# Finer-grained streaming of the first expert weight matrix: gate chunk split into two loads, with a matching release semaphore and wait counts

A Trainium2 kernel in raw Bass, reviewed for correctness before it was run.

## The reference

~~~python
import jax, jax.numpy as jnp
from jax import lax
import numpy as np
D_MODEL = 1024
BATCH = 1
SEQ = 256
DEPTH = 1
DEC_BATCH = 8
DEC_SEQ = 8
PAST_LEN = 2048
PAGE_SIZE = 128
HEAD_DIM = 64
N_Q_HEADS = 8
N_KV_HEADS = 2
GROUP = N_Q_HEADS // N_KV_HEADS
ATTN_WIDTH = N_Q_HEADS * HEAD_DIM
KV_WIDTH = N_KV_HEADS * HEAD_DIM
WINDOW = 128
ROPE_THETA = 500000.0
ROPE_DIM = HEAD_DIM // 4
CONV_WIDTH = D_MODEL - ATTN_WIDTH
CONV_K = 31
MIX_WIDTH = ATTN_WIDTH + CONV_WIDTH
IN_WIDTH = ATTN_WIDTH + 2 * KV_WIDTH + 2 * CONV_WIDTH
N_EXPERTS = 32
TOP_K = 4
D_FF = D_MODEL
SWIGLU_LIMIT = 7.0
SWIGLU_ALPHA = 1.702
MOE_BLOCK = 256
RMS_EPS = 1e-5
LN_EPS = 1e-5
kernel_name = "hymba_swa_sink_conformer_conv_moe_step"
def rms_norm(x, g):
    xf = x.astype(jnp.float32)
    y = xf * lax.rsqrt(jnp.mean(xf * xf, axis=-1, keepdims=True) + RMS_EPS)
    return (y * g.astype(jnp.float32)).astype(x.dtype)
def layer_norm(x, g, b):
    xf = x.astype(jnp.float32)
    mu = jnp.mean(xf, axis=-1, keepdims=True)
    xc = xf - mu
    var = jnp.mean(xc * xc, axis=-1, keepdims=True)
    y = xc * lax.rsqrt(var + LN_EPS) * g.astype(jnp.float32) + b.astype(jnp.float32)
    return y.astype(x.dtype)
def partial_rotary(x, pos):
    half = ROPE_DIM // 2
    inv_freq = jnp.power(jnp.float32(ROPE_THETA), -jnp.arange(half, dtype=jnp.float32) * 2.0 / ROPE_DIM)
    ang = pos.astype(jnp.float32)[:, None] * inv_freq[None, :]
    cos = jnp.cos(ang)[:, None, :]
    sin = jnp.sin(ang)[:, None, :]
    xr = x[..., :ROPE_DIM].astype(jnp.float32)
    x1, x2 = xr[..., :half], xr[..., half:]
    rot = jnp.concatenate([x1 * cos - x2 * sin, x2 * cos + x1 * sin], axis=-1).astype(x.dtype)
    return jnp.concatenate([rot, x[..., ROPE_DIM:]], axis=-1)
def banded_sink_attention(q, k, v, q_pos, k_pos, sinks):
    scale = HEAD_DIM ** -0.5
    s = jnp.einsum('nbqhgd,nbkhd->nbhgqk', q.astype(jnp.float32), k.astype(jnp.float32)) * scale
    diff = q_pos[:, :, None] - k_pos[:, None, :]
    valid = (diff >= 0) & (diff < WINDOW) & (k_pos >= 0)[:, None, :]
    s = jnp.where(valid[None, :, None, None], s, -jnp.inf)
    sink = sinks.astype(jnp.float32).reshape(N_KV_HEADS, GROUP)[:, :, None, None]
    m = jnp.maximum(jnp.max(s, axis=-1, keepdims=True), sink)
    p = jnp.exp(s - m)
    p = p / (jnp.sum(p, axis=-1, keepdims=True) + jnp.exp(sink - m))
    o = jnp.einsum('nbhgqk,nbkhd->nbqhgd', p, v.astype(jnp.float32))
    return o.astype(v.dtype)
def prompt_window_attention(q, k, v, sinks):
    N, S = q.shape[0], q.shape[1]
    NB = S // WINDOW
    qb = q.reshape(N, NB, WINDOW, N_KV_HEADS, GROUP, HEAD_DIM)
    kb = k.reshape(N, NB, WINDOW, N_KV_HEADS, HEAD_DIM)
    vb = v.reshape(N, NB, WINDOW, N_KV_HEADS, HEAD_DIM)
    prev = lambda t: jnp.concatenate([jnp.zeros_like(t[:, :1]), t[:, :-1]], axis=1)
    kc = jnp.concatenate([prev(kb), kb], axis=2)
    vc = jnp.concatenate([prev(vb), vb], axis=2)
    base = jnp.arange(NB, dtype=jnp.int32)[:, None] * WINDOW
    q_pos = base + jnp.arange(WINDOW, dtype=jnp.int32)[None, :]
    k_pos = base - WINDOW + jnp.arange(2 * WINDOW, dtype=jnp.int32)[None, :]
    o = banded_sink_attention(qb, kc, vc, q_pos, k_pos, sinks)
    return o.reshape(N, S, ATTN_WIDTH)
def sample_window_attention(q, k, v, k_buf, v_buf, sinks):
    N, T = q.shape[0], q.shape[1]
    kc = jnp.concatenate([k_buf, k], axis=1)
    vc = jnp.concatenate([v_buf, v], axis=1)
    q_pos = PAST_LEN + jnp.arange(T, dtype=jnp.int32)[None, :]
    k_pos = PAST_LEN - WINDOW + jnp.arange(WINDOW + T, dtype=jnp.int32)[None, :]
    o = banded_sink_attention(q.reshape(N, 1, T, N_KV_HEADS, GROUP, HEAD_DIM),
                              kc[:, None], vc[:, None], q_pos, k_pos, sinks)
    return o.reshape(N, T, ATTN_WIDTH), kc[:, -WINDOW:], vc[:, -WINDOW:]
def conformer_conv(u, gate, ctx, w, b, ln_g, ln_b):
    a = u * jax.nn.sigmoid(gate)
    padded = jnp.concatenate([ctx.astype(a.dtype), a], axis=1)
    y = lax.conv_general_dilated(padded, w[:, None, :], window_strides=(1,), padding='VALID',
                                 dimension_numbers=('NWC', 'WIO', 'NWC'),
                                 feature_group_count=CONV_WIDTH) + b
    y = jax.nn.silu(layer_norm(y, ln_g, ln_b))
    return y, padded[:, -(CONV_K - 1):]
def clamped_swiglu(h):
    x_glu = jnp.minimum(h[..., :D_FF], SWIGLU_LIMIT)
    x_lin = jnp.clip(h[..., D_FF:], -SWIGLU_LIMIT, SWIGLU_LIMIT)
    return x_glu * jax.nn.sigmoid(SWIGLU_ALPHA * x_glu) * (x_lin + 1.0)
def moe(x, router_w, router_b, w1, b1, w2, b2):
    T = x.shape[0]
    logits = (x @ router_w + router_b).astype(jnp.float32)
    top_vals, top_idx = lax.top_k(logits, TOP_K)
    gates = jax.nn.softmax(top_vals, axis=-1).astype(x.dtype)
    A = T * TOP_K
    e_flat = top_idx.reshape(A)
    tok_flat = jnp.arange(A, dtype=jnp.int32) // TOP_K
    g_flat = gates.reshape(A)
    order = jnp.argsort(e_flat)
    e_sorted = e_flat[order]
    counts = jnp.bincount(e_flat, length=N_EXPERTS)
    starts = jnp.cumsum(counts) - counts
    padded = (counts + MOE_BLOCK - 1) // MOE_BLOCK * MOE_BLOCK
    pad_ends = jnp.cumsum(padded)
    pad_starts = pad_ends - padded
    dest = pad_starts[e_sorted] + jnp.arange(A, dtype=jnp.int32) - starts[e_sorted]
    n_blocks = -(-(A + N_EXPERTS * (MOE_BLOCK - 1)) // MOE_BLOCK)
    P = n_blocks * MOE_BLOCK
    row_tok = jnp.full((P,), T, dtype=jnp.int32).at[dest].set(tok_flat[order])
    row_gate = jnp.zeros((P,), dtype=x.dtype).at[dest].set(g_flat[order])
    blk_exp = jnp.minimum(jnp.searchsorted(pad_ends, jnp.arange(n_blocks, dtype=jnp.int32) * MOE_BLOCK,
                                           side='right'), N_EXPERTS - 1).astype(jnp.int32)
    x_pad = jnp.concatenate([x, jnp.zeros((1, x.shape[1]), x.dtype)], axis=0)
    def run_block(args):
        tok, e = args
        h = x_pad[tok] @ w1[e] + b1[e]
        return clamped_swiglu(h) @ w2[e] + b2[e]
    out = lax.map(run_block, (row_tok.reshape(n_blocks, MOE_BLOCK), blk_exp))
    out = out.reshape(P, -1) * row_gate[:, None]
    return jnp.zeros((T + 1, x.shape[1]), x.dtype).at[row_tok].add(out)[:T]
def split_in(z):
    N, S = z.shape[0], z.shape[1]
    k0 = ATTN_WIDTH
    v0 = k0 + KV_WIDTH
    u0 = v0 + KV_WIDTH
    g0 = u0 + CONV_WIDTH
    q = z[..., :k0].reshape(N, S, N_Q_HEADS, HEAD_DIM)
    k = z[..., k0:v0].reshape(N, S, N_KV_HEADS, HEAD_DIM)
    v = z[..., v0:u0].reshape(N, S, N_KV_HEADS, HEAD_DIM)
    return q, k, v, z[..., u0:g0], z[..., g0:]
def setup_inputs(seed: int = 0) -> dict:
    key = jax.random.key(seed)
    ks = jax.random.split(key, 24)
    f32 = jnp.float32
    nrm = lambda k, shape, s: jax.random.normal(k, shape, f32) * s
    return {
        "x_prompt": nrm(ks[0], (BATCH, SEQ, D_MODEL), 1.0),
        "x_sample": nrm(ks[1], (DEC_BATCH, DEC_SEQ, D_MODEL), 1.0),
        "cache_k": nrm(ks[2], (DEPTH, DEC_BATCH, WINDOW, N_KV_HEADS, HEAD_DIM), 1.0),
        "cache_v": nrm(ks[3], (DEPTH, DEC_BATCH, WINDOW, N_KV_HEADS, HEAD_DIM), 1.0),
        "state_conv": nrm(ks[4], (DEPTH, DEC_BATCH, CONV_K - 1, CONV_WIDTH), 0.5),
        "attn_norm_g": 1.0 + nrm(ks[5], (DEPTH, D_MODEL), 0.01),
        "w_in": nrm(ks[6], (DEPTH, D_MODEL, IN_WIDTH), D_MODEL ** -0.5),
        "attn_sinks": nrm(ks[7], (DEPTH, N_Q_HEADS), 0.5),
        "conv_w": nrm(ks[8], (DEPTH, CONV_K, CONV_WIDTH), CONV_K ** -0.5),
        "conv_b": nrm(ks[9], (DEPTH, CONV_WIDTH), 0.01),
        "conv_ln_g": 1.0 + nrm(ks[10], (DEPTH, CONV_WIDTH), 0.01),
        "conv_ln_b": nrm(ks[11], (DEPTH, CONV_WIDTH), 0.01),
        "w_out": nrm(ks[12], (DEPTH, MIX_WIDTH, D_MODEL), MIX_WIDTH ** -0.5),
        "ffn_norm_g": 1.0 + nrm(ks[13], (DEPTH, D_MODEL), 0.01),
        "router_w": nrm(ks[14], (DEPTH, D_MODEL, N_EXPERTS), D_MODEL ** -0.5),
        "router_b": nrm(ks[15], (DEPTH, N_EXPERTS), 0.01),
        "w1": nrm(ks[16], (DEPTH, N_EXPERTS, D_MODEL, 2 * D_FF), D_MODEL ** -0.5),
        "b1": nrm(ks[17], (DEPTH, N_EXPERTS, 2 * D_FF), 0.01),
        "w2": nrm(ks[18], (DEPTH, N_EXPERTS, D_FF, D_MODEL), D_FF ** -0.5),
        "b2": nrm(ks[19], (DEPTH, N_EXPERTS, D_MODEL), 0.01),
        "final_norm_g": 1.0 + nrm(ks[20], (D_MODEL,), 0.01),
    }
def reference(x_prompt, x_sample, cache_k, cache_v, state_conv, attn_norm_g, w_in, attn_sinks,
              conv_w, conv_b, conv_ln_g, conv_ln_b, w_out, ffn_norm_g, router_w, router_b,
              w1, b1, w2, b2, final_norm_g):
    xp, xs = x_prompt, x_sample
    Bp, Sp = xp.shape[0], xp.shape[1]
    Bs, Ss = xs.shape[0], xs.shape[1]
    pos_p = jnp.arange(Sp, dtype=jnp.int32)
    pos_s = PAST_LEN + jnp.arange(Ss, dtype=jnp.int32)
    kp_l, vp_l, cp_l, ks_l, vs_l, cs_l = [], [], [], [], [], []
    for l in range(DEPTH):
        qp, kp, vp, up, gp = split_in(rms_norm(xp, attn_norm_g[l]) @ w_in[l])
        qs, ks_, vs_, us, gs = split_in(rms_norm(xs, attn_norm_g[l]) @ w_in[l])
        qp, kp = partial_rotary(qp, pos_p), partial_rotary(kp, pos_p)
        qs, ks_ = partial_rotary(qs, pos_s), partial_rotary(ks_, pos_s)
        att_p = prompt_window_attention(qp, kp, vp, attn_sinks[l])
        att_s, nk_s, nv_s = sample_window_attention(qs, ks_, vs_, cache_k[l], cache_v[l], attn_sinks[l])
        zero_ctx = jnp.zeros((Bp, CONV_K - 1, CONV_WIDTH), up.dtype)
        cv_p, nc_p = conformer_conv(up, gp, zero_ctx, conv_w[l], conv_b[l], conv_ln_g[l], conv_ln_b[l])
        cv_s, nc_s = conformer_conv(us, gs, state_conv[l], conv_w[l], conv_b[l], conv_ln_g[l], conv_ln_b[l])
        xp = xp + jnp.concatenate([att_p, cv_p], axis=-1) @ w_out[l]
        xs = xs + jnp.concatenate([att_s, cv_s], axis=-1) @ w_out[l]
        kp_l.append(kp[:, -WINDOW:]); vp_l.append(vp[:, -WINDOW:]); cp_l.append(nc_p)
        ks_l.append(nk_s); vs_l.append(nv_s); cs_l.append(nc_s)
        hf = jnp.concatenate([rms_norm(xp, ffn_norm_g[l]).reshape(Bp * Sp, D_MODEL),
                              rms_norm(xs, ffn_norm_g[l]).reshape(Bs * Ss, D_MODEL)], axis=0)
        mo = moe(hf, router_w[l], router_b[l], w1[l], b1[l], w2[l], b2[l])
        xp = xp + mo[:Bp * Sp].reshape(Bp, Sp, D_MODEL)
        xs = xs + mo[Bp * Sp:].reshape(Bs, Ss, D_MODEL)
    y_prompt = rms_norm(xp, final_norm_g)
    y_sample = rms_norm(xs, final_norm_g)
    return (y_prompt, y_sample, jnp.stack(kp_l), jnp.stack(vp_l), jnp.stack(cp_l),
            jnp.stack(ks_l), jnp.stack(vs_l), jnp.stack(cs_l))
_drawn_inputs = setup_inputs
def setup_inputs(seed=0):
    import zlib
    import numpy as np
    out = dict(_drawn_inputs(seed))
    spreads = {}
    factors = {'attn_sinks': 8.0, 'b1': 8.0, 'b2': 8.0, 'final_norm_g': 5.882}
    for name, (base, spread) in spreads.items():
        noise = np.random.default_rng([zlib.crc32(name.encode()), seed]).standard_normal(out[name].shape)
        drawn = base * np.exp(spread * noise) if base else spread * noise
        out[name] = __import__('jax').numpy.asarray(drawn.astype(out[name].dtype))
    for name, factor in factors.items():
        out[name] = (out[name] * factor).astype(out[name].dtype)
    return out
~~~

## The kernel before

This version passed the check below.

Parts that the change does not touch are left out, as marked.

~~~python
from contextlib import ExitStack
import concourse.bass as bass
from concourse import mybir
F32 = mybir.dt.float32
U32 = mybir.dt.uint32
I32 = mybir.dt.int32
ALU = mybir.AluOpType
ACT = mybir.ActivationFunctionType
AX = mybir.AxisListType
P = 128
D = 1024
KD = D // P
NT = 3
TOK = 320
TPAD = NT * P
PROMPT = 256
NB = 8
NS = 8
W = 128
HD = 64
G = 4
CW = 512
CJ = CW // P
TAPS = 31
CTX = TAPS - 1
TAP3 = 25
E = 32
F = 1024
FT = F // P
SLOTS = 64
TOPK = 4
XB = 4
MAXB = 54
TRASH = 2 * TOK
EPS = 1e-5
LIMIT = 7.0
ALPHA = 1.702
C_ID, C_UP, C_ONE, C_ROT, C_IS = 0, 128, 256, 384, 512
C_IM = 640
C_IE = C_IM + MAXB
C_TK = C_IE + E
C_PAD = C_TK + NT
C_S1 = C_PAD + NT
C_S2 = C_S1 + 1
C_SG = C_S2 + 1
C_N = C_SG + G
A_COS, A_SIN = 0, TOK
A_CK = 2 * TOK
A_SK = A_CK + NT * 8
A_MP = A_SK + NT * 8
A_MS = A_MP + 2 * W
A_N = A_MS + 2 * 192
OUTS = 2 * (1 + NB) + 1 + NB
GROUPS = [(0, 4, 128, 0, 0), (1, 4, 128, 512, 1), (0, 4, 256, 1024, 2), (1, 4, 256, 2048, 4),
          (0, 2, 192, 3072, 6), (1, 2, 192, 3584, 7)]
def tables():
    import numpy as np
    c = np.zeros((P, C_N), np.float32)
    p = np.arange(P)
    c[:, C_ID:C_ID + P] = np.eye(P)
    c[:, C_UP:C_UP + P] = p[:, None] < p[None, :]
    c[:, C_ONE:C_ONE + P] = 1
    for o in (0, HD):
        for i in range(8):
            c[o + 8 + i, C_ROT + o + i] = -1
            c[o + i, C_ROT + o + 8 + i] = 1
    c[:, C_IS:C_IS + P] = p[None, :] % SLOTS
    c[:, C_IM:C_IM + MAXB] = np.arange(MAXB)[None, :]
    c[:, C_IE:C_IE + E] = np.arange(E)[None, :]
    tok = np.arange(NT)[None, :] * P + p[:, None]
    c[:, C_TK:C_TK + NT] = tok + 1
    c[:, C_PAD:C_PAD + NT] = np.where(tok < TOK, 0, -1000)
    half = p // SLOTS
    c[:, C_S1] = TRASH + p - half + 2
    c[:, C_S2] = half - 2
    c[:, C_SG:C_SG + G] = (p[:, None] // NS) % G == np.arange(G)[None, :]
    a = np.zeros((P, A_N), np.float32)
    pos = np.concatenate([np.arange(PROMPT), np.tile(2048 + np.arange(NS), NB)]).astype(np.float32)
# ... lines 79 to 101 left out
def hybrid_step(nc, x_prompt, x_sample, cache_k, cache_v, state_conv, attn_norm_g, w_in, attn_sinks,
# ... lines 103 to 105 left out
    with ExitStack() as ctx:
        def sb(name, shape, dt=F32):
            return ctx.enter_context(nc.sbuf_tensor(name, shape, dt))
        def sem(name):
            return ctx.enter_context(nc.semaphore(name))
        def bc(ap, n):
            return ap.unsqueeze(len(ap.shape)).to_broadcast([*ap.shape, n])
        WA = sb("WA", [P, 16384])
        WB = sb("WB", [P, 16384])
# ... lines 115 to 139 left out
        SALL = c3
        C = sb("C", [P, C_N])
        ident = C[:, C_ID:C_ID + P]
        ones = C[:, C_ONE:C_ONE + P]
        X = sb("X", [P, NT, D])
        XT = sb("XT", [P, KD, TPAD])
        mixT = XT
        M1 = sb("M1", [P, 2752])
        A = M1[:, 0:A_N]
# ... lines 149 to 151 left out
        H = [M1[:, 0:1024], M1[:, 1024:2048]]
# ... lines 153 to 162 left out
        GT = M1[0:E, 2112:2112 + TPAD]
# ... lines 164 to 202 left out
        ysb = XTf[:, 0:512]
        swi = XTf[:, 512:1024]
        act_h = XTf[:, 1024:1536]
        hT = XTf[:, 1536:2048].rearrange("p (s h t) -> p s h t", s=4, h=2)
        sel = XTf[:, 2048:2304].rearrange("p (q s) -> p q s", q=4)
        fin = WA[:, 0:3072].rearrange("p (i n) -> p i n", i=NT)
        junk = WA[:, 6144:9216].rearrange("p (i n) -> p i n", i=NT)
        gfin = WA[:, 4096:5120]
        b2_sb = WA[0:E, 5120:6144]
        PS = ctx.enter_context(nc.psum_tensor("PS", [P, 8, 512], F32))
        KVP = PS[:, 0:2, :].rearrange("p b n -> p (b n)")[:, 0:768].rearrange("p (i n) -> p i n", i=NT)
        consts_in, aconsts_in, x_in, rows_in = sem("consts_in"), sem("aconsts_in"), sem("x_in"), sem("rows_in")
        caches_in, late_in = sem("caches_in"), sem("late_in")
        ug_in = [sem("ug_in0"), sem("ug_in1")]
        kv_in, q_in, wout_in, wout2_in = (sem(n) for n in ("kv_in", "q_in", "wout_in", "wout2_in"))
        w1_in = [[sem(f"w1_in{u}{c}") for c in range(4)] for u in range(2)]
        w2_in = [sem("w2_in0"), sem("w2_in1")]
        tail_in = sem("tail_in")
        fin_in = [sem(f"fin_in{i}") for i in range(NT)]
        out_done, new_out, acc_init, y_out = sem("out_done"), sem("new_out"), sem("acc_init"), sem("y_out")
        h_out = [sem(f"h_out{i}") for i in range(NT)]
        names = ("pads early_tp par_ok st_ok pad_ok ssq_ok var_ok std_ok xn_ok xt_tp xt_v xt_a ug_done sg_ok a_ok "
                 "conv_prod conv_add part_ok conv_ok kv_done kv_ok q_done q_ok rot_done rq_ok qT_ok krot_ok kT_tp kT_ok kc_tp kc_ok s_done s_evac nm_ok "
                 "exp_ok p_ok pt_done pt_ok pt_ok2 o_done o_ok ln1 xc_ok sq_ok ln2 lnv_ok lns_ok z_ok mixc_ok "
                 "ct_tp ct_ok op_done x2_ok ssq2_ok var2_ok std2_ok h_ok h_tp hT_ok hT_used lg_done lgs_ok d_ok ge_ok m_ok g_ok rk_done an_ok "
                 "ohm_ok rhs_ok route_ok tab_done tab_ok gt_tp gt_ok vec act pool").split()
        S = {n: sem(n) for n in names}
        xg_ready, pool_step, xtp_ready, xT_ready = sem("xg_ready"), sem("pool_step"), sem("xtp_ready"), sem("xT_ready")
        gate_half = sem("gate_half")
        gate_done, lin_done, g_ready, sig_ready = sem("gate_done"), sem("lin_done"), sem("g_ready"), sem("sig_ready")
        h_ready, htp_ready, hT_ready = sem("h_ready"), sem("htp_ready"), sem("hT_ready")
        sel_ready, yp_ready, y_ready, y_free, added = sem("sel_ready"), sem("yp_ready"), sem("y_ready"), sem("y_free"), sem("added")
        b1_in, vstep, turn, all_added, b2_in = (sem(n) for n in ("b1_in", "vstep", "turn", "all_added", "b2_in"))
        turned = sem("turned")
        fsum, fssq, fvar, fstd, b2_done, y_ok = sem("fsum"), sem("fssq"), sem("fvar"), sem("fstd"), sem("b2_done"), sem("y_ok")
        w1_v = w1.rearrange("l e (k p) n -> p (l e) k n", p=P)
        w2_v = w2.rearrange("l e (k p) n -> p (l e) k n", p=P)
        win_v = w_in[0].rearrange("(k p) n -> p k n", p=P)
        acc_t = acc_dram.rearrange("(i p h) n -> p i (h n)", p=P, h=2)
        nk_sv = nk_s[0].rearrange("b w h d -> b w (h d)")
        nv_sv = nv_s[0].rearrange("b w h d -> b w (h d)")
        def load_w1(eng, u, e, chunks=range(4)):
            for c in chunks:
                k0, n0 = 4 * (c % 2), F * (c // 2)
                src = w1_v[:, e, k0:k0 + 4, n0:n0 + F] if isinstance(e, int) else \
                    w1_v[:, bass.ds(e, 1), k0:k0 + 4, n0:n0 + F].rearrange("p o k n -> p (o k) n")
                eng.dma_start(w1buf[u][:, c], src).then_inc(w1_in[u][c], 16)
        def load_w2(eng, e):
            for c in range(2):
                src = w2_v[:, e, 4 * c:4 * c + 4, :] if isinstance(e, int) else \
                    w2_v[:, bass.ds(e, 1), 4 * c:4 * c + 4, :].rearrange("p o k n -> p (o k) n")
                eng.dma_start(w2buf[:, 4 * c:4 * c + 4, :], src).then_inc(w2_in[c], 16)
        rows = [(par_rows[0:8, :], attn_norm_g[0].rearrange("(k p) -> k p", p=P)),
                (par_rows[8:16, :], ffn_norm_g[0].rearrange("(k p) -> k p", p=P)),
                (par_rows[16:20, :], conv_b[0].rearrange("(k p) -> k p", p=P)),
                (par_rows[20:24, :], conv_ln_g[0].rearrange("(k p) -> k p", p=P)),
                (par_rows[24:28, :], conv_ln_b[0].rearrange("(k p) -> k p", p=P)),
                (cw_rows, conv_w[0]),
                (st_rows, state_conv[0].rearrange("b t n -> (b t) n").rearrange("(q p) n -> p q n", q=2))]
        def Hs(i):
            return H[i % 2]
        PT_ORDER = [(0, 0), (1, 0), (2, 0), (2, 1), (3, 0), (3, 1), (4, 0), (5, 0)]
        PT_BANK = [0, 1, 6, 7, 6, 7, 6, 7]
        PT_N = len(PT_ORDER)
        def pt_moves(n):
            g, kb = PT_ORDER[n]
            o, b = GROUPS[g][3], PT_BANK[n]
            if g < 4:
                return [(SALL[:, o + 512 * kb:o + 512 * kb + 512], PS[:, b, :])]
            return [(SALL[:, o:o + 256], PS[:, b, 0:256]), (SALL[0:64, o + 256:o + 512], PS[0:64, b, 256:512])]
        def turned_p(eng, copy, n):
            eng.wait_ge(S["pt_done"], n + 2 if n in (2, 4) else n + 1)
            for dst, src in pt_moves(n):
                last = copy(dst, src)
            return last
        OB = [(2, 3), (4, 5)]
        BB = [(1, 2), (4, 5), (6, 7)]
        block = ctx.enter_context(nc.Block())
        @block.sync
        def _(sp):
            sp.dma_start(X[:, 0:2, :], x_prompt[0].rearrange("(i p) n -> p i n", p=P)).then_inc(x_in, 16)
            sp.dma_start(X[0:64, 2, :], x_sample.rearrange("b t n -> (b t) n")).then_inc(x_in, 16)
            for dst, src in rows:
                sp.dma_start(dst, src).then_inc(rows_in, 16)
            for n in range(2):
                for o in (768, 1280):
                    o += 256 * n
                    sp.dma_start(win[:, :, o:o + 256], win_v[:, :, o:o + 256]).then_inc(ug_in[n], 16)
            sp.dma_start(win[:, :, 512:768], win_v[:, :, 512:768]).then_inc(kv_in, 16)
            sp.dma_start(win[:, :, 0:512], win_v[:, :, 0:512]).then_inc(q_in, 16)
            sp.dma_start(A, aconsts).then_inc(aconsts_in, 16)
            sp.dma_start(ck_rows, cache_k[0].rearrange("b w h d -> w b (h d)")).then_inc(caches_in, 16)
            sp.dma_start(cv_rows, cache_v[0].rearrange("b w h d -> w b (h d)")).then_inc(caches_in, 16)
            sp.dma_start(sinks8, attn_sinks[0].partition_broadcast(P)).then_inc(caches_in, 16)
            sp.dma_start(rw[:, :, :], router_w[0].rearrange("(k p) e -> p k e", p=P)).then_inc(late_in, 16)
            sp.dma_start(rb[:, :], router_b[0].partition_broadcast(P)).then_inc(late_in, 16)
            sp.dma_start(b1q[:, :], b1[0].rearrange("e (q n) -> (e q) n", n=512)).then_inc(b1_in, 16)
            load_w1(sp, 0, 0, range(2))
            sp.dma_start(wout[:, G:KD, :], w_out[0, 512:1024, :].rearrange("(j p) n -> p j n", p=P)).then_inc(wout2_in, 16)
            sp.wait_ge(S["conv_ok"], CJ)
            sp.wait_ge(S["ct_tp"], 2)
            for h in range(2):
                sp.dma_start(wout[64 * h:64 * h + 64, 0:G, :],
                             w_out[0, 256 * h:256 * h + 256, :].rearrange("(g d) n -> d g n", g=G)).then_inc(wout_in, 16)
            sp.wait_ge(S["q_done"], 4)
            load_w1(sp, 1, 1, range(3))
            sp.wait_ge(S["krot_ok"], 1)
            for n, (dst_p, dst_s) in enumerate(((nk_p, nk_sv), (nv_p, nv_sv))):
                sp.dma_start(dst_p[0, 0].rearrange("w h d -> w (h d)"), kv[:, 1, P * n:P * n + P]).then_inc(new_out, 16)
                for b in range(NB):
                    sp.dma_start(dst_s[b, W - NS:W, :], kv[NS * b:NS * b + NS, 2, P * n:P * n + P]).then_inc(new_out, 16)
            sp.wait_ge(S["ct_ok"], 2)
            sp.dma_start(nc_p[0, 0], ct_out[0:CTX, 0:512]).then_inc(new_out, 16)
            for b in range(NB):
                sp.dma_start(nc_s[0, b, CTX - NS:CTX, :], ct_out[NS * b:NS * b + NS, 512:1024]).then_inc(new_out, 16)
            sp.wait_ge(S["o_done"], 6)
            sp.wait_ge(S["mixc_ok"], CJ)
            load_w1(sp, 0, 0, range(2, 4))
            load_w1(sp, 1, 1, range(3, 4))
            sp.wait_ge(S["op_done"], NT)
            load_w2(sp, 0)
            sp.wait_ge(S["tab_ok"], 6)
            with sp.Fori(0, E // 2 - 2) as i:
                for u in range(2):
                    end = sp.value_load(cnt_i[0:1, bass.ds(2 * i + (E + u + 1), 1)], min_val=1, max_val=MAXB - 2)
                    sp.wait_ge(gate_half, end)
                    load_w1(sp, u, 2 * i + u + 2, [0])
                    sp.wait_ge(gate_done, end)
                    load_w1(sp, u, 2 * i + u + 2, [1])
                    sp.wait_ge(lin_done, end)
                    load_w1(sp, u, 2 * i + u + 2, range(2, 4))
                    sp.wait_ge(yp_ready, end)
                    load_w2(sp, 2 * i + u + 1)
            for e in range(E - 4, E - 1):
                end = sp.value_load(cnt_i[0:1, E + e + 1:E + e + 2], min_val=1, max_val=MAXB - 2)
                if e < E - 2:
                    sp.wait_ge(gate_half, end)
                    load_w1(sp, e % 2, e + 2, [0])
                    sp.wait_ge(gate_done, end)
                    load_w1(sp, e % 2, e + 2, [1])
                if e == E - 3:
                    sp.wait_ge(yp_ready, end)
                    load_w2(sp, e + 1)
                if e < E - 2:
                    sp.wait_ge(lin_done, end)
                    load_w1(sp, e % 2, e + 2, range(2, 4))
                if e == E - 4:
                    sp.wait_ge(yp_ready, end)
                    load_w2(sp, e + 1)
            sp.wait_ge(lin_done, end)
            sp.wait_ge(yp_ready, end)
            load_w2(sp, E - 1)
            sp.dma_start(gfin, final_norm_g.partition_broadcast(P)).then_inc(tail_in, 16)
            sp.dma_start(b2_sb, b2[0]).then_inc(b2_in, 16)
            sp.wait_ge(all_added, 1)
            for i in range(NT):
                sp.dma_start(fin[:, i, :], acc_t[:, i, :]).then_inc(fin_in[i], 16)
            for i in range(NT):
                sp.wait_ge(y_ok, i + 1)
                if i < 2:
                    sp.dma_start(y_prompt[0, P * i:P * i + P, :], fin[:, i, :]).then_inc(y_out, 16)
                else:
                    sp.dma_start(y_sample.rearrange("b t n -> (b t) n"), fin[0:64, i, :]).then_inc(y_out, 16)
            sp.wait_ge(y_out, 16 * NT)
        @block.scalar
        def _(act):
            step = [0]
            def own(ins):
                step[0] += 1
                ins.then_inc(S["act"], 1)
                act.wait_ge(S["act"], step[0])
            act.dma_start(C[:, :], consts).then_inc(consts_in, 16)
            for i in range(NT):
# ... lines 376 to 391 left out
            for k in range(1, KD, 2):
                act.wait_ge(S["xt_tp"], k + 1)
                act.activation(XT[:, k, :], PS[:, k, 0:TPAD], ACT.Copy, scale=par[:, k:k + 1]).then_inc(S["xt_a"], 1)
            def products(n0, n1):
                for n in range(n0, n1):
                    j, t = (1, n) if n < TAPS else (CJ - 1, TAP3 + n - TAPS)
                    first = n in (0, TAPS)
                    dst = prod[:, n % 3, :] if not first else part3 if n else yc[:, 1, :]
                    if n == TAPS:
                        act.wait_ge(S["a_ok"], CJ)
                    if n > 3:
                        act.wait_ge(S["conv_add"], n - 3 - (n - 3 >= TAPS))
                    for d, a in ((dst[:, 0:PROMPT], aP[:, j, t:t + PROMPT]),
                                 (dst[:, PROMPT:TOK].rearrange("p (b t) -> p b t", b=NB), aS[:, j, :, t:t + NS])):
                        if n == 0:
                            last = act.activation(d, a, ACT.Identity, scale=cwT[:, 1, t:t + 1], bias=par[:, 17:18])
                        else:
                            last = act.activation(d, a, ACT.Copy, scale=cwT[:, j, t:t + 1])
                    last.then_inc(S["conv_prod"], 1)
# ... lines 411 to 448 left out
            act.wait_ge(S["conv_add"], 2 * TAPS - TAP3 - 2)
            act.wait_ge(S["ct_tp"], 1)
            act.copy(ct_out[0:CTX, 0:512], PS[0:CTX, 6, :]).then_inc(S["ct_ok"], 1)
            act.wait_ge(S["ct_tp"], 2)
            act.copy(ct_out[0:64, 512:1024], PS[0:64, 5, :]).then_inc(S["ct_ok"], 1)
            for j in range(CJ):
                act.wait_ge(S["z_ok"], j + 1)
# ... lines 456 to 467 left out
            for i in range(NT):
                act.wait_ge(S["x2_ok"], 2 * i + 2)
                act.activation(junk2, X[:, i, :], ACT.Square, accum_out=ssq[:, i:i + 1]).then_inc(S["ssq2_ok"], 1)
                act.wait_ge(S["var2_ok"], i + 1)
                act.activation(std[:, i:i + 1], var[:, i:i + 1], ACT.Sqrt).then_inc(S["std2_ok"], 1)
            act.wait_ge(S["d_ok"], 1)
            act.activation(ge, ge, ACT.Exp).then_inc(S["ge_ok"], 1)
            act.wait_ge(S["ohm_ok"], 1)
            for i in range(NT):
# ... lines 477 to 482 left out
            with act.Fori(0, total) as m:
# ... lines 484 to 490 left out
                act.wait_ge(yp_ready, m + 1)
                act.activation(ysb, PS[:, 3, :], ACT.Copy, scale=wtab[:, bass.ds(m, 1)]).then_inc(y_ready, 1)
            for i in range(NT + 1):
                if i < NT:
# ... lines 495 to 500 left out
        def _(pe):
# ... lines 502 to 506 left out
            def router(i):
                pe.wait_ge(S["x2_ok"], 2 * i + 2)
                pair = [6, 7]
                if i:
                    pe.wait_ge(S["hT_ok"], i)
                for k in range(KD):
                    last = nc.tensor.transpose(PS[:, pair[k // 4], P * (k % 4):P * (k % 4) + P], X[:, i, P * k:P * k + P], ident)
                last.then_inc(S["h_tp"], 1)
                keep_clock(1)
                pe.wait_ge(S["hT_ok"], i + 1)
                for k in range(KD):
                    last = nc.tensor.matmul(PS[:, 1, E * i:E * i + E], hTr[:, k, :], rw[:, k, :], start=(k == 0), stop=(k == KD - 1))
                last.then_inc(S["lg_done"], 1)
            def turn_x():
                for k in range(KD):
# ... lines 522 to 585 left out
            for j in range(CJ):
                last = tp(PS[0:CTX, 6, P * j:P * j + P], aP[:, j, PROMPT:PROMPT + CTX], ident)
            last.then_inc(S["ct_tp"], 1)
            pe.wait_ge(S["qT_ok"], G)
            pe.wait_ge(S["an_ok"], CJ)
            for j in range(CJ):
                last = tp(PS[0:64, 5, P * j:P * j + P], a_new[:, j, :], ident)
            last.then_inc(S["ct_tp"], 1)
            pe.wait_ge(S["xc_ok"], CJ)
            for j in range(CJ):
# ... lines 596 to 601 left out
            for n, (h, R, K, o, bank) in enumerate(GROUPS):
                hp = slice(64 * h, 64 * h + 64)
                if n == 3:
                    pe.wait_ge(S["ct_ok"], 2)
                if n < 4:
                    blk = n // 2
# ... lines 608 to 623 left out
            def turn_p(n):
# ... lines 625 to 627 left out
                if n < 4:
                    pe.wait_ge(S["s_evac"], n + 1 if n < 2 else n + 3)
                elif n < 6:
                    pe.wait_ge(S["pt_ok"], n - 3)
# ... lines 632 to 642 left out
            def wait_turned(n):
                if n in (2, 3):
                    pe.wait_ge(S["pt_ok"], n - 1)
                else:
                    pe.wait_ge(S["pt_ok2"], n + 1 if n < 2 else n - 1)
            def values(n, bank, first_kb, last_kb):
                g, kb = PT_ORDER[n]
# ... lines 650 to 652 left out
                return mm(PS[hp, bank, :], kv[:, kb, P + 64 * h:P + 64 * h + 64], SALL[:, o + 512 * kb:o + 512 * kb + 512],
                          start=first_kb, stop=last_kb)
            def out_projection(i, ks, ns=range(2)):
                for n in ns:
                    for k in ks:
# ... lines 658 to 701 left out
            for i in range(NT):
                if i < 2:
                    last = out_projection(i, range(G))
                else:
                    for k in range(KD):
                        for n in range(2):
                            last = mm(PS[64 * n:64 * n + 64, 0, :], mixT[:, k, PROMPT:TOK], wout[:, k, 512 * n:512 * n + 512],
                                      start=(k == 0), stop=(k == KD - 1))
                last.then_inc(S["op_done"], 1)
                if i >= 1:
                    router(i - 1)
            router(NT - 1)
            pe.wait_ge(S["m_ok"], 1)
            mm(PS[:, 0, 0:E * (NT + 1)], ones, cum[:, :, :].rearrange("p i e -> p (i e)"), start=True, stop=False, skip_group_check=True)
            last = mm(PS[:, 0, 0:E * NT], C[:, C_UP:C_UP + P], Mm[:, :, :].rearrange("p i e -> p (i e)"), start=False, stop=True,
                      skip_group_check=True)
            last.then_inc(S["rk_done"], 1)
            keep_clock(8)
            pe.wait_ge(S["route_ok"], 1)
# ... lines 721 to 726 left out
            last.then_inc(S["tab_done"], 1)
            pe.wait_ge(S["g_ok"], 1)
            for i in range(NT):
                last = tp(PS[0:E, 5, P * i:P * i + P], Gg[:, i, :], ident)
            last.then_inc(S["gt_tp"], 1)
            keep_clock(6)
            pe.wait_ge(S["tab_ok"], 6)
            pe.wait_ge(xg_ready, 16)
            turn_x()
            with pe.Fori(0, E // 2) as i:
                for u in range(2):
                    nblk = pe.value_load(cnt_i[0:1, bass.ds(2 * i + u, 1)], min_val=1, max_val=XB + 1)
                    at = pe.value_load(cnt_i[0:1, bass.ds(E + 2 * i + u, 1)], min_val=0, max_val=MAXB - 3)
                    with pe.Fori(0, nblk) as b:
                        m = at + b
                        pe.wait_ge(xT_ready, m + 1)
                        pe.wait_ge(sel_ready, 2 * i + u + 1)
                        for s, done in ((0, gate_done), (1, lin_done)):
                            if s:
                                pe.wait_ge(xg_ready, 16 * m + 32)
                                pe.sem_inc(turned, 1)
                                turn_x()
                            for n in range(2):
                                mm(PS[64 * n:64 * n + 64, 1 + s, :], sel[:, 2 * s + n, :], b1q[:, :], start=True, stop=False)
                            for k in range(KD):
                                c = 2 * s + k // 4
                                if k % 4 == 0:
                                    pe.wait_ge(w1_in[u][c], 16 * i + 16)
                                for n in range(2):
                                    last = mm(PS[64 * n:64 * n + 64, 1 + s, :], xTe[:, SLOTS * k:SLOTS * k + SLOTS],
                                              w1buf[u][:, c, k % 4, 512 * n:512 * n + 512], start=False, stop=(k == KD - 1))
                                if s == 0 and k == 3:
                                    last.then_inc(gate_half, 1)
                            last.then_inc(done, 1)
                        for c in range(2):
                            pe.wait_ge(h_ready, 2 * m + c + 1)
                            for s in range(2):
                                o = P * (2 * c + s)
                                last = tp(PS[:, 4 + c, P * s:P * s + P], act_h[:, o:o + P], ident)
                            last.then_inc(htp_ready, 1)
                        for c in range(2):
                            pe.wait_ge(w2_in[c], 16 * (2 * i + u) + 16)
                        for s in range(4):
                            if s % 2 == 0:
                                pe.wait_ge(hT_ready, 2 * m + s // 2 + 1)
                            for h in range(2):
                                for n in range(2):
                                    last = mm(PS[64 * n:64 * n + 64, 3, :], hT[:, s, h, :], w2buf[:, 4 * h + s, 512 * n:512 * n + 512],
                                              start=(s == 0 and h == 0), stop=(s == 3 and h == 1))
                        last.then_inc(yp_ready, 1)
            pe.wait_ge(S["gt_ok"], 1)
            pe.wait_ge(b2_in, 16)
            for i in range(NT):
                for n in range(2):
                    last = mm(PS[:, BB[i][n], :], GT[:, P * i:P * i + P], b2_sb[:, 512 * n:512 * n + 512], start=True, stop=True)
                last.then_inc(b2_done, 1)
        @block.vector
        def _(dve):
            v = nc.vector
            step = [0]
            def own(ins):
                step[0] += 1
                ins.then_inc(S["vec"], 1)
                dve.wait_ge(S["vec"], step[0])
            v.memset(X[64:128, 2, :], 0.0).then_inc(S["pads"], 1)
            v.memset(aP[:, :, 0:CTX], 0.0).then_inc(S["pad_ok"], 1)
# ... lines 793 to 812 left out
            for j in (0, 2, 3):
                dve.wait_ge(S["a_ok"], j + 1)
                taps = TAP3 if j == CJ - 1 else TAPS
                for t in range(taps):
                    pin, sin = aP[:, j, t:t + PROMPT], aS[:, j, :, t:t + NS]
# ... lines 818 to 822 left out
                    else:
                        last = t == TAPS - 1
                        dve.wait_ge(S["vec"], step[0] - 1)
                        v.scalar_tensor_tensor(yc[:, j, 0:PROMPT], pin, w, yc[:, j, 0:PROMPT], ALU.mult, ALU.add)\
                            .then_inc(S["vec"], 1)
                        dve.wait_ge(S["vec"], step[0])
                        v.scalar_tensor_tensor(ys[:, j], sin, w, ys[:, j], ALU.mult, ALU.add)\
                            .then_inc(S["conv_ok"] if last else S["vec"], 1)
                        if last:
                            step[0] -= 1
# ... lines 833 to 835 left out
                    if j == 2 and t == 12:
                        gated(3)
            dve.wait_ge(S["vec"], step[0])
            dve.wait_ge(S["part_ok"], 1)
            v.tensor_tensor(yc[:, CJ - 1, :], yc[:, CJ - 1, :], part3, ALU.add).then_inc(S["conv_ok"], 1)
# ... lines 841 to 860 left out
            def scores(g):
# ... lines 862 to 867 left out
                else:
                    src = PS[:, bank, 0:R * K].rearrange("p (r k) -> p r k", r=R)
                    mask = A[:, A_MS:A_MS + 384].rearrange("p (r k) -> p r k", r=2)
                v.tensor_tensor(s, src, mask, ALU.add).then_inc(S["s_evac"], 1)
                dve.wait_ge(S["s_evac"], g + 1)
                own(v.tensor_reduce(mx[:, g, 0:R], s, AX.X, ALU.max))
# ... lines 874 to 900 left out
            def top(i):
                dve.wait_ge(S["lg_done"], i + 1)
                own(v.scalar_tensor_tensor(lg[:, i, :], PS[:, 1, E * i:E * i + E], rstd[:, i:i + 1], rb[:, :], ALU.mult, ALU.add))
                own(v.max(v8[:, i, :], lg[:, i, :]))
                v.max_index(i8[:, i, :], v8[:, i, :], lg[:, i, :]).then_inc(S["vec"], 1)
                step[0] += 1
            def finish_rows(i):
                for n in range(2):
                    x = X[:, i, 512 * n:512 * n + 512] if i < 2 else X[0:64, i, 512 * n:512 * n + 512]
                    v.tensor_tensor(x, PS[:, OB[i][n], :] if i < 2 else PS[64 * n:64 * n + 64, 0, :], x, ALU.add)\
                        .then_inc(S["x2_ok"], 1)
                dve.wait_ge(S["ssq2_ok"], i + 1)
                v.tensor_scalar(var[:, i:i + 1], ssq[:, i:i + 1], 1.0 / D, EPS, ALU.mult, ALU.add).then_inc(S["var2_ok"], 1)
                if i:
                    top(i - 1)
                dve.wait_ge(S["h_tp"], i + 1)
                if i:
                    dve.wait_ge(S["lg_done"], i)
                v.tensor_tensor(hTr[:, :, :], PS[:, 6:8, :].rearrange("p b (k t) -> p (b k) t", k=4), bc(par[:, 8:16], P), ALU.mult)\
                    .then_inc(S["hT_ok"], 1)
                dve.wait_ge(S["std2_ok"], i + 1)
                own(v.reciprocal(rstd[:, i:i + 1], std[:, i:i + 1]))
                if i == 2:
                    dve.wait_ge(h_out[0], 16)
                v.tensor_scalar(Hs(i), X[:, i, :], rstd[:, i:i + 1], None, ALU.mult).then_inc(S["h_ok"], 1)
            for i in range(NT):
                dve.wait_ge(S["op_done"], i + 1)
                finish_rows(i)
            top(NT - 1)
            dve.wait_ge(S["vec"], step[0])
            v.tensor_tensor(ge, v8[:, :, 0:TOPK], v8[:, :, 0:1].to_broadcast([P, NT, TOPK]), ALU.subtract).then_inc(S["d_ok"], 1)
            own(v.tensor_copy(idf, i8[:, :, 0:TOPK]))
            own(v.tensor_tensor(idf, idf, bc(C[:, C_PAD:C_PAD + NT], TOPK), ALU.add))
# ... lines 934 to 942 left out
            own(v.tensor_tensor(cum[:, 2, :], Mm[:, 0, :], Mm[:, 1, :], ALU.add))
            v.tensor_tensor(cum[:, 3, :], cum[:, 2, :], Mm[:, 2, :], ALU.add).then_inc(S["m_ok"], 1)
            dve.wait_ge(S["m_ok"], 1)
            dve.wait_ge(S["ge_ok"], 1)
            own(v.tensor_reduce(gs, ge, AX.X, ALU.add))
            own(v.reciprocal(gs, gs))
            own(v.tensor_tensor(ge, ge, bc(gs, TOPK), ALU.mult))
            dve.wait_ge(S["rk_done"], 1)
            v.memset(zero, 0.0)
            v.tensor_copy(rc[:, 0:NT * E], PS[:, 0, 0:NT * E])
# ... lines 953 to 978 left out
            own(v.tensor_tensor(tmp4, oh, bc(ge.rearrange("p i k -> p k i"), E), ALU.mult))
            v.tensor_reduce(Gg, tmp4[:, :, :, :].rearrange("p k i e -> p i e k"), AX.X, ALU.add).then_inc(S["g_ok"], 1)
            dve.wait_ge(S["g_ok"], 1)
            dve.wait_ge(S["tab_done"], 1)
            v.tensor_copy(wtab[:, :], PS[:, 1, MAXB:2 * MAXB]).then_inc(S["tab_ok"], 1)
# ... lines 984 to 994 left out
            with dve.Fori(0, E) as e:
                v.tensor_copy(sel, bc(C[:, bass.ds(4 * e + C_ID, 4)], SLOTS)).then_inc(sel_ready, 1)
                nblk = dve.value_load(cnt_i[0:1, bass.ds(e, 1)], min_val=1, max_val=XB + 1)
                at = dve.value_load(cnt_i[0:1, bass.ds(E + e, 1)], min_val=0, max_val=MAXB - 3)
                with dve.Fori(0, nblk) as b:
                    m = at + b
                    dve.wait_ge(gate_done, m + 1)
                    v.tensor_scalar(gate, PS[:, 1, :], LIMIT, None, ALU.min).then_inc(g_ready, 1)
                    dve.wait_ge(sig_ready, m + 1)
# ... lines 1004 to 1031 left out
        def _(pool):
            g = nc.gpsimd
            pool.wait_ge(S["ug_done"], 1)
            for src, dst in ((cache_k, nk_s), (cache_v, nv_s)):
                pool.dma_start(dst[0, :, 0:W - NS].rearrange("b w h d -> b (w h d)"),
                               src[0, :, NS:W].rearrange("b w h d -> b (w h d)")).then_inc(out_done, 16)
            pool.dma_start(nc_s[0, :, 0:CTX - NS, :].rearrange("b t n -> b (t n)"),
                           state_conv[0, :, NS:CTX, :].rearrange("b t n -> b (t n)")).then_inc(out_done, 16)
# ... lines 1040 to 1051 left out
            for j in range(CJ):
                pool.wait_ge(S["a_ok"], j + 1)
                g.tensor_copy(a_new[:, j, :].rearrange("p (b t) -> p b t", b=NB), aS[:, j, :, CTX:CTX + NS]).then_inc(S["an_ok"], 1)
            pool.wait_ge(aconsts_in, 16)
            pool.wait_ge(S["kv_ok"], 1)
# ... lines 1057 to 1077 left out
            for i in range(NT):
                pool.wait_ge(S["x2_ok"], 2 * i + 2)
                pool.dma_start(acc_t[:, i, :], X[:, i, :]).then_inc(acc_init if i < NT - 1 else added, 16)
                pool.wait_ge(S["h_ok"], i + 1)
                pool.dma_start(h_dram[P * i:P * i + P, :], Hs(i)).then_inc(h_out[i], 16)
            pool.wait_ge(S["tab_ok"], 6)
# ... lines 1084 to 1100 left out
            with pool.Fori(0, total) as m:
                pool.wait_ge(xg_ready, 16 * m + 32)
                pool.wait_ge(xtp_ready, m + 2)
                pool.sem_inc(turn, 1)
                g.tensor_copy(gcol[:, :], gtab[:, bass.ds(m + 2, 1)]).then_inc(turn, 1)
                pool.wait_ge(turn, 3 * m + 5)
                pool.sem_inc(pool_step, 1)
                gather(m + 2)
                pool.wait_ge(added, 16 * m + 16)
                pool.sem_inc(y_free, 1)
                g.tensor_copy(scol[:, :], stab[:, bass.ds(m, 1)]).then_inc(turn, 1)
                pool.wait_ge(turn, 3 * m + 6)
                pool.wait_ge(y_ready, m + 1)
# ... lines 1114 to 1120 left out
_INS = ["x_prompt", "x_sample", "cache_k", "cache_v", "state_conv", "attn_norm_g", "w_in", "attn_sinks",
        "conv_w", "conv_b", "conv_ln_g", "conv_ln_b", "w_out", "ffn_norm_g", "router_w", "router_b",
        "w1", "b1", "w2", "b2", "final_norm_g"]
_OUTS = [(1, PROMPT, D), (NB, NS, D), (1, 1, W, 2, HD), (1, 1, W, 2, HD), (1, 1, CTX, CW),
         (1, NB, W, 2, HD), (1, NB, W, 2, HD), (1, NB, CTX, CW)]
def kernel(**inputs):
# ... lines 1127 to 1133 left out
    for name, a in [*((n, inputs[n]) for n in _INS), ("consts", consts), ("aconsts", aconsts)]:
        a = _np.ascontiguousarray(a)
        arrays[f"in_{name}_dram"] = a
        args.append(nc.dram_tensor(f"in_{name}_dram", a.shape, _mybir.dt.from_np(a.dtype), kind="ExternalInput").ap())
    for i, shape in enumerate(_OUTS):
        args.append(nc.dram_tensor(f"out_{i}_dram", shape, F32, kind="ExternalOutput").ap())
    args.append(nc.dram_tensor("h_rows", (TPAD, D), F32, kind="Internal").ap())
    args.append(nc.dram_tensor("acc_rows", (2 * TPAD, D // 2), F32, kind="Internal").ap())
# ... lines 1142 to 1145 left out
~~~

## The change

The first quarter of each expert's `w1` tile is now fetched as two smaller DMAs, so that its buffer can be refilled earlier. `PIECES` describes the five loads per expert, and `GATE` and `LINEAR` name the groups. A new semaphore `gate_quarter` lets the sync engine refill rows 0 and 1 as soon as the tensor engine has read them, ahead of `gate_half`. Two semaphore names no longer needed are dropped.

~~~diff
--- before.py
+++ after.py
@@ -49,8 +49,10 @@
 A_SK = A_CK + NT * 8
 A_MP = A_SK + NT * 8
 A_MS = A_MP + 2 * W
 A_N = A_MS + 2 * 192
+PIECES = [(0, 0, 2), (0, 2, 2), (1, 4, 4), (2, 0, 4), (3, 4, 4)]
+GATE, LINEAR = [0, 1, 2], [3, 4]
 OUTS = 2 * (1 + NB) + 1 + NB
 GROUPS = [(0, 4, 128, 0, 0), (1, 4, 128, 512, 1), (0, 4, 256, 1024, 2), (1, 4, 256, 2048, 4),
           (0, 2, 192, 3072, 6), (1, 2, 192, 3584, 7)]
 def tables():
@@ -223,13 +225,13 @@
         h_out = [sem(f"h_out{i}") for i in range(NT)]
         names = ("pads early_tp par_ok st_ok pad_ok ssq_ok var_ok std_ok xn_ok xt_tp xt_v xt_a ug_done sg_ok a_ok "
                  "conv_prod conv_add part_ok conv_ok kv_done kv_ok q_done q_ok rot_done rq_ok qT_ok krot_ok kT_tp kT_ok kc_tp kc_ok s_done s_evac nm_ok "
                  "exp_ok p_ok pt_done pt_ok pt_ok2 o_done o_ok ln1 xc_ok sq_ok ln2 lnv_ok lns_ok z_ok mixc_ok "
-                 "ct_tp ct_ok op_done x2_ok ssq2_ok var2_ok std2_ok h_ok h_tp hT_ok hT_used lg_done lgs_ok d_ok ge_ok m_ok g_ok rk_done an_ok "
+                 "ct_tp ct_ok op_done x2_ok ssq2_ok var2_ok std2_ok h_ok h_tp hT_ok lg_done d_ok ge_ok m_ok g_ok rk_done an_ok "
                  "ohm_ok rhs_ok route_ok tab_done tab_ok gt_tp gt_ok vec act pool").split()
         S = {n: sem(n) for n in names}
         xg_ready, pool_step, xtp_ready, xT_ready = sem("xg_ready"), sem("pool_step"), sem("xtp_ready"), sem("xT_ready")
-        gate_half = sem("gate_half")
+        gate_quarter, gate_half = sem("gate_quarter"), sem("gate_half")
         gate_done, lin_done, g_ready, sig_ready = sem("gate_done"), sem("lin_done"), sem("g_ready"), sem("sig_ready")
         h_ready, htp_ready, hT_ready = sem("h_ready"), sem("htp_ready"), sem("hT_ready")
         sel_ready, yp_ready, y_ready, y_free, added = sem("sel_ready"), sem("yp_ready"), sem("y_ready"), sem("y_free"), sem("added")
         b1_in, vstep, turn, all_added, b2_in = (sem(n) for n in ("b1_in", "vstep", "turn", "all_added", "b2_in"))
@@ -240,14 +242,15 @@
         win_v = w_in[0].rearrange("(k p) n -> p k n", p=P)
         acc_t = acc_dram.rearrange("(i p h) n -> p i (h n)", p=P, h=2)
         nk_sv = nk_s[0].rearrange("b w h d -> b w (h d)")
         nv_sv = nv_s[0].rearrange("b w h d -> b w (h d)")
-        def load_w1(eng, u, e, chunks=range(4)):
-            for c in chunks:
-                k0, n0 = 4 * (c % 2), F * (c // 2)
-                src = w1_v[:, e, k0:k0 + 4, n0:n0 + F] if isinstance(e, int) else \
-                    w1_v[:, bass.ds(e, 1), k0:k0 + 4, n0:n0 + F].rearrange("p o k n -> p (o k) n")
-                eng.dma_start(w1buf[u][:, c], src).then_inc(w1_in[u][c], 16)
+        def load_w1(eng, u, e, pieces):
+            for n in pieces:
+                c, k0, ks = PIECES[n]
+                n0 = F * (c // 2)
+                src = w1_v[:, e, k0:k0 + ks, n0:n0 + F] if isinstance(e, int) else \
+                    w1_v[:, bass.ds(e, 1), k0:k0 + ks, n0:n0 + F].rearrange("p o k n -> p (o k) n")
+                eng.dma_start(w1buf[u][:, c, k0 % 4:k0 % 4 + ks], src).then_inc(w1_in[u][c], 16)
         def load_w2(eng, e):
             for c in range(2):
                 src = w2_v[:, e, 4 * c:4 * c + 4, :] if isinstance(e, int) else \
                     w2_v[:, bass.ds(e, 1), 4 * c:4 * c + 4, :].rearrange("p o k n -> p (o k) n")
@@ -296,17 +299,17 @@
             sp.dma_start(sinks8, attn_sinks[0].partition_broadcast(P)).then_inc(caches_in, 16)
             sp.dma_start(rw[:, :, :], router_w[0].rearrange("(k p) e -> p k e", p=P)).then_inc(late_in, 16)
             sp.dma_start(rb[:, :], router_b[0].partition_broadcast(P)).then_inc(late_in, 16)
             sp.dma_start(b1q[:, :], b1[0].rearrange("e (q n) -> (e q) n", n=512)).then_inc(b1_in, 16)
-            load_w1(sp, 0, 0, range(2))
+            load_w1(sp, 0, 0, GATE)
             sp.dma_start(wout[:, G:KD, :], w_out[0, 512:1024, :].rearrange("(j p) n -> p j n", p=P)).then_inc(wout2_in, 16)
             sp.wait_ge(S["conv_ok"], CJ)
             sp.wait_ge(S["ct_tp"], 2)
             for h in range(2):
                 sp.dma_start(wout[64 * h:64 * h + 64, 0:G, :],
                              w_out[0, 256 * h:256 * h + 256, :].rearrange("(g d) n -> d g n", g=G)).then_inc(wout_in, 16)
             sp.wait_ge(S["q_done"], 4)
-            load_w1(sp, 1, 1, range(3))
+            load_w1(sp, 1, 1, [*GATE, LINEAR[0]])
             sp.wait_ge(S["krot_ok"], 1)
             for n, (dst_p, dst_s) in enumerate(((nk_p, nk_sv), (nv_p, nv_sv))):
                 sp.dma_start(dst_p[0, 0].rearrange("w h d -> w (h d)"), kv[:, 1, P * n:P * n + P]).then_inc(new_out, 16)
                 for b in range(NB):
@@ -316,37 +319,35 @@
             for b in range(NB):
                 sp.dma_start(nc_s[0, b, CTX - NS:CTX, :], ct_out[NS * b:NS * b + NS, 512:1024]).then_inc(new_out, 16)
             sp.wait_ge(S["o_done"], 6)
             sp.wait_ge(S["mixc_ok"], CJ)
-            load_w1(sp, 0, 0, range(2, 4))
-            load_w1(sp, 1, 1, range(3, 4))
+            load_w1(sp, 0, 0, LINEAR)
+            load_w1(sp, 1, 1, LINEAR[1:])
             sp.wait_ge(S["op_done"], NT)
             load_w2(sp, 0)
             sp.wait_ge(S["tab_ok"], 6)
             with sp.Fori(0, E // 2 - 2) as i:
                 for u in range(2):
                     end = sp.value_load(cnt_i[0:1, bass.ds(2 * i + (E + u + 1), 1)], min_val=1, max_val=MAXB - 2)
-                    sp.wait_ge(gate_half, end)
-                    load_w1(sp, u, 2 * i + u + 2, [0])
-                    sp.wait_ge(gate_done, end)
-                    load_w1(sp, u, 2 * i + u + 2, [1])
+                    for n, read in zip(GATE, (gate_quarter, gate_half, gate_done)):
+                        sp.wait_ge(read, end)
+                        load_w1(sp, u, 2 * i + u + 2, [n])
                     sp.wait_ge(lin_done, end)
-                    load_w1(sp, u, 2 * i + u + 2, range(2, 4))
+                    load_w1(sp, u, 2 * i + u + 2, LINEAR)
                     sp.wait_ge(yp_ready, end)
                     load_w2(sp, 2 * i + u + 1)
             for e in range(E - 4, E - 1):
                 end = sp.value_load(cnt_i[0:1, E + e + 1:E + e + 2], min_val=1, max_val=MAXB - 2)
                 if e < E - 2:
-                    sp.wait_ge(gate_half, end)
-                    load_w1(sp, e % 2, e + 2, [0])
-                    sp.wait_ge(gate_done, end)
-                    load_w1(sp, e % 2, e + 2, [1])
+                    for n, read in zip(GATE, (gate_quarter, gate_half, gate_done)):
+                        sp.wait_ge(read, end)
+                        load_w1(sp, e % 2, e + 2, [n])
                 if e == E - 3:
                     sp.wait_ge(yp_ready, end)
                     load_w2(sp, e + 1)
                 if e < E - 2:
                     sp.wait_ge(lin_done, end)
-                    load_w1(sp, e % 2, e + 2, range(2, 4))
+                    load_w1(sp, e % 2, e + 2, LINEAR)
                 if e == E - 4:
                     sp.wait_ge(yp_ready, end)
                     load_w2(sp, e + 1)
             sp.wait_ge(lin_done, end)
@@ -750,14 +751,15 @@
                                 mm(PS[64 * n:64 * n + 64, 1 + s, :], sel[:, 2 * s + n, :], b1q[:, :], start=True, stop=False)
                             for k in range(KD):
                                 c = 2 * s + k // 4
                                 if k % 4 == 0:
-                                    pe.wait_ge(w1_in[u][c], 16 * i + 16)
+                                    step = 32 if c == 0 else 16
+                                    pe.wait_ge(w1_in[u][c], step * i + step)
                                 for n in range(2):
                                     last = mm(PS[64 * n:64 * n + 64, 1 + s, :], xTe[:, SLOTS * k:SLOTS * k + SLOTS],
                                               w1buf[u][:, c, k % 4, 512 * n:512 * n + 512], start=False, stop=(k == KD - 1))
-                                if s == 0 and k == 3:
-                                    last.then_inc(gate_half, 1)
+                                if s == 0 and k in (1, 3):
+                                    last.then_inc(gate_quarter if k == 1 else gate_half, 1)
                             last.then_inc(done, 1)
                         for c in range(2):
                             pe.wait_ge(h_ready, 2 * m + c + 1)
                             for s in range(2):
~~~

## The check

The check is the build for the chip, then a run in the instruction-level simulator with its race detector on. The run must end, and the outputs must be finite and agree with the reference within bounds. The ways it can end:

A. it passes
B. a data race: two accesses to the same memory (SBUF, PSUM or DRAM) that nothing orders, a PSUM bank conflict among them
C. a semaphore race: a wait that different increments can meet, or an increment or clear that is not ordered with a wait and can change what the wait sees
D. deadlock or hang: instructions wait on each other for ever, whether the build finds the cycle, the simulator stops, or the run times out
E. NaN or inf turns up in an output or on the way
F. wrong values: finite, but they differ from the reference by more than the check allows
G. a read of memory that was never written or still holds another tile's data, or an access out of bounds
H. the build refuses the kernel: no space, an operand or instruction that the hardware rules do not allow, or a check of the builder such as low-precision accumulation
I. the chip stops the program with an error

## The review, before the run

**Piece geometry.** The old chunk `c` covered `k0 = 4 * (c % 2)` and `n0 = F * (c // 2)`.
- Pieces (0,0,2) and (0,2,2) fill `w1buf[u][:, 0, 0:2]` and `[:, 0, 2:4]` from source rows 0–1 and 2–3 at column 0.
- (1,4,4) fills chunk 1 from rows 4–7 at column 0.
- (2,0,4) and (3,4,4) give `n0 = F` and rows 0–3 and 4–7.
- The slice `k0 % 4:k0 % 4 + ks` yields 0:2, 2:4, 0:4, 0:4, 0:4. Source and destination shapes agree, in the `bass.ds` form too.

**Coverage of experts.**
- Expert 0 gets `GATE` early and `LINEAR` later.
- Expert 1 gets `[*GATE, LINEAR[0]]`, then `LINEAR[1:]`, which is piece 4. No piece is missed or repeated, and the staging over the aliased arenas keeps its earlier gates.
- The loop runs i = 0..13 and loads experts 2..29. The tail with e = 28, 29 loads 30 and 31.

**Count on `w1_in[u][0]`.** Two DMAs of 16 each raise it per expert. The total per `u` is 32 + 14·32 + 32 = 512. PE waits `step * i + step` with step 32, so the last wait (i = 15) is 512. Chunks 1 to 3 stay at 16 per expert and end at 256. `xg_ready` already counts well past 512, so the magnitude is not new.

**Can a partial load meet the wait?** This place deserves the least trust, because two in-flight DMAs share a semaphore. A false pass at 32i+32 would need an increment from the next round.
- The next round's piece 0 is issued only after `gate_quarter` reaches `end`, the block total through the expert that last used this `u`.
- That increment sits on the k = 1 matmul of that expert's last block, after PE's final wait on this value. Later blocks of one expert repeat an already satisfied wait.
- So at every wait exactly 32(i+1) has been issued, and reaching it means both pieces landed. `ug_in` and `caches_in` already share a semaphore between loads.

**Write after read in `w1buf`.**
- Piece 0 overwrites rows 0–1, last read at k = 0 and 1. `gate_quarter` is on the n = 1 matmul at k = 1, the last of those reads. PE matmuls complete in program order, as the Trainium skill's TensorE page states.
- Piece 1 overwrites rows 2–3 after `gate_half` at k = 3.
- Piece 2 follows `gate_done` at k = 7. Pieces 3 and 4 follow `lin_done`.
- `zip(GATE, (gate_quarter, gate_half, gate_done))` pairs them in that order.

**Increment counts.** `if s == 0 and k in (1, 3)` raises each release semaphore once per block, so its value after block m is m+1. This is the unit in which `end` is expressed. The k = 7 increment of `done` is on a different matmul.

**Deadlock.** In the loop and at e = 28, SP waits in the order PE produces: quarter, half, done, lin, yp. Expert e+1 uses the other buffer, and its `w2` is loaded after expert e's `yp_ready`, as before. The tail order for e = 28 and 29 is unchanged. No PE wait depends on a load that SP holds behind a later PE event.

**Names and build.**
- `step` in the PE body is a new local. The `step = [0]` lists belong to the scalar and vector functions, and there is no PE self-ordering semaphore.
- `hT_used` and `lgs_ok` have no user in the shown code. The `hTr` reuse is covered by `dve.wait_ge(S["lg_done"], i)`. A use in an omitted line would give a KeyError, a small residual risk.
- The semaphore total falls by one.
- `load_w1` lost its default argument, but every shown call passes pieces, and those calls cover all experts.
- SP gains two dynamic DMAs per trip and PE one more register expression, a slight register risk.

**Numerics and PSUM.** Matmul order, accumulation flags, banks and dtypes do not change. The tail reuse of `WA` for `gfin`, `b2_sb` and `fin` keeps its `lin_done` gate.

Chances: A 93%, B 1.5%, C 1.5%, D 1%, E 0.3%, F 0.7%, G 0.5%, H 1.3%, I 0.2%.
Forecast: A

## The result

The version passed the check.

## Which parts matter

Each of these was run through the same check:

- the change without its part at lines 320 to 333 (from `load_w1(sp, 0, 0, range(2, 4))`) of the kernel before: failed with a data race ("RaceCondition: Single-core race (core 0) / WRITE(WB) without proper synchronization with prior op WRITE(WB) that updates w1_in12 to 16, but this WRITE only waited on w1_in12 >= 0. Both are SDMA packets (numbered per (queue, engine) ring, over the whole run, in the order their producers registered them): prior is packets on HWDGE queue of SP (qSPDynamicHW) engines 0,1,2,3,4,5,6,7,8,9,10,11,12,13,14,15 (#31 on engine 0); current is packets on HWDGE queue of SP (qSPDynamicHW) engines 0,1,2,3,4,5,6,7,8,9,10,11,12,13,14,15 (#61 on engine 0): same ring (engine")
- the change without its part at lines 754 to 759 (from `pe.wait_ge(w1_in[u][c], 16 * i + 16)`) of the kernel before: deadlocked ("DeadlockException: Deadlock detected! / simulate(): machine quiescent with 9 timeline(s) still parked — deadlock: /   core 0 I-1452: parked on SemWait { wait: SyncWait { sync_type: semaphore, id: 120, ant_name: Some("w2_in0"), wait_mode: sem_ge_reg, wait_value: None, wait_reg: Some("PE_tmp_1448") }, receive_overhead_ns: 12 }")

## Why

The change holds because three things moved together: the numbering of the loads, the new release points, and the wait total of the split chunk. Two of the hunks were run with that part left out, and both runs failed.

**Piece numbers.** `load_w1` now takes indices into `PIECES`, not chunk numbers. Expert 0 gets `GATE` and then `LINEAR`. Expert 1 gets `[*GATE, LINEAR[0]]` and then `LINEAR[1:]`. These are the same chunks at the same places as before.

The first run kept the old lines 320 to 333, which hold the later loads of experts 0 and 1 and the old loop on SP. There `load_w1(sp, 1, 1, range(3, 4))` names piece 3, which is chunk 2. `[*GATE, LINEAR[0]]` has already loaded that chunk. The report fits: a `WRITE(WB)` against a prior `WRITE(WB)` that "updates w1_in12 to 16", where `w1_in12` is `w1_in[1][2]`. By the same count expert 0 would load piece 2 twice and lack piece 4. The report does not name that, and why is not settled.

**Release of the split chunk.** SP refills rows 0 and 1 after `gate_quarter`, rows 2 and 3 after `gate_half`, and chunk 1 after `gate_done`. PE raises the first two in `if s == 0 and k in (1, 3):`, on the n = 1 matmul, which is the last read of those rows in the block. Each rises once per block, so `end`, a running block total, is the right unit.

The run without the PE hunk shows what a missing producer does. In code order, PE finishes expert 0, whose `w2` is loaded before the loop. In expert 1 it comes to `pe.wait_ge(w2_in[c], 16 * (2 * i + u) + 16)`.

In SP's first trip, the wait on `gate_quarter` stands ahead of `load_w2(sp, 2 * i + u + 1)`, which loads expert 1. `end` is at least 1 and nothing raises `gate_quarter`. So SP never reaches the load, and PE waits for SP. The tool counts nine parked timelines, and the printed part of its message shows one, PE parked on `w2_in0`. That this is expert 1 is counted from the code, since the message prints no wait value.

**Arrival of the split chunk.** Pieces 0 and 1 each add 16 to `w1_in[u][0]`, so a round is worth 32. `step = 32 if c == 0 else 16` matches this. Both loop forms on SP add one pair per expert, which with the pair loaded before the loops makes 512 by the last round.

The next round's piece 0 is issued only after `gate_quarter` reaches `end`, which is after PE's last wait on the current total. At each wait only 32(i+1) can have been issued, so reaching it means both pieces landed. A wait of `16 * i + 16` would lag by a round or more from i = 1 on.

**Not settled.** The deadlock run removed the total of 32 and the `gate_quarter` increments together, and the missing increments suffice to explain the stop. A version with only the old wait total was not run. Neither was one with only the old tail, or one with the releases swapped. The removal of `hT_used` and `lgs_ok` is covered by the passing build, not by a separate run.

## On a chip

No chip run is shown. The Trainium skill's DMA page says that an intermediate semaphore value does not tell which bytes have landed. The code respects this by waiting for the full 32 with no later load on that semaphore issued, and the release increments sit on matmuls, but whether the finer split saves time on a chip rests on nothing shown.

## The review in hindsight

The forecast was right. The deciding step was the count on `w1_in[u][0]`: the review worked out 32 per round and then asked whether a later load could fill an earlier total. It closed that with the position of `gate_quarter`, "after PE's final wait on this value". It also counted the release semaphores once per block and checked that "No piece is missed or repeated".

The two runs with a part left out fail on the piece numbering and on the PE-side release, both of which the review had traced. The place it trusted least, the semaphore shared by two loads, is not isolated by any run, so the pass agrees with that argument without testing its alternative.

No real flaw stands out. It noted the risk of a removed semaphore name still in use and rated it small, and the build bore that out.

## What to carry to other kernels

When a load is split, check three things together: every caller that names pieces by index, the wait total of the shared arrival semaphore, and the producer of each new release semaphore. Leaving the old indices in some callers gave a write-write race here. Leaving out the PE-side hunk gave a deadlock whose printed message names a different semaphore, so trace from the parked wait back to the load that never issued. Where two DMAs share one semaphore, check that the wait asks for the full running sum of both and that nothing later on that semaphore can be issued before the last wait for that sum is over, unless the issuing engine has itself waited for that sum or is ordered after a wait for it.
